# A change to a kernel

A Trainium2 kernel in raw Bass. Each change is traced through the code before it is run; then its result is given, and at the end why.

## The inputs

From the reference program:

~~~python
D_MODEL = 1024
BATCH = 1
SEQ = 256
DEPTH = 2
GRID_W = 64
CTX_LEN = 256
HEAD_DIM = 64
ATTN_WIDTH = D_MODEL // 2
N_Q_HEADS = ATTN_WIDTH // HEAD_DIM
N_KV_HEADS = 2
Q_GROUP = N_Q_HEADS // N_KV_HEADS
KV_WIDTH = N_KV_HEADS * HEAD_DIM
ATTN_SCALE = HEAD_DIM ** -0.5
Q_BLOCK = 128
ROPE_THETA = 10000.0
POOL_WINDOWS = (2, 4, 8, 16)
POOL_WIDTH = D_MODEL - ATTN_WIDTH
POOL_GROUP_DIM = POOL_WIDTH // len(POOL_WINDOWS)
IN_A_WIDTH = ATTN_WIDTH + 2 * KV_WIDTH + POOL_WIDTH
OUT_A_WIDTH = ATTN_WIDTH + POOL_WIDTH
CHUNK = 128
GMLP_WIDTH = D_MODEL
GMLP_GROUPS = 8
GMLP_GROUP_DIM = GMLP_WIDTH // GMLP_GROUPS
D_FF = 2816
N_MOD = 9
EPS = 1e-6
N_EVEN = (DEPTH + 1) // 2
N_ODD = DEPTH // 2
CHUNK_2 = 64
ROPE_BASE = 10000.0
RET_HEADS = 4
RET_DIM = 128
RET_VDIM = 128
ATT_HEADS = 8
ATT_DIM = 64
ATT_LEFT_CHUNKS = 8
REL_CLIP = 128
REL_SIZE = CHUNK_2 - 1 + REL_CLIP + 1
SB_HEADS = 16
SB_DIM = 64
SB_BLOCK = 128
N_EXPERTS = 16
N_GROUPS = 4
TOP_K = 2
D_EXPERT = 512
def setup_inputs(seed=0):
    out = dict(first_inputs(seed))
    for name, value in second_inputs(seed + 1).items():
        if name != "x":
            out[name + "_2"] = value
    return out
def setup_inputs(seed=0):
    import zlib
    import numpy as np
    out = dict(_drawn_inputs(seed))
    spreads = {}
    factors = {'qk_norm_g': 5.309,
     'norm1_g_2': 4.371,
     'att_q_norm_g_2': 5.34,
     'att_k_norm_g_2': 7.848,
     'att_rel_bias_2': 3.883}
    for name, (base, spread) in spreads.items():
        noise = np.random.default_rng([zlib.crc32(name.encode()), seed]).standard_normal(out[name].shape)
        drawn = base * np.exp(spread * noise) if base else spread * noise
        out[name] = __import__('jax').numpy.asarray(drawn.astype(out[name].dtype))
    for name, factor in factors.items():
        out[name] = (out[name] * factor).astype(out[name].dtype)
    return out
~~~

## The kernel

This version passes the check below. Parts that the changes do not touch are left out, as marked.

~~~python
from contextlib import ExitStack
import numpy as np
import concourse.bass as bass
from concourse import mybir
ALU = mybir.AluOpType
ACT = mybir.ActivationFunctionType
AX = mybir.AxisListType
F32 = mybir.dt.float32
F32R = mybir.dt.float32r
P = 128
D = 1024
KT = D // P
S = 256
TT = S // P
FF = 2816
FT = FF // P
# ... lines 17 to 21 left out
NE, NG, DE = 16, 4, 512
ET = DE // P
REL = 192
BIG = 1e30
UW = KT * 2 * P
CAP = 96
GROUP = 4
MOE_SLOTS = 5
MOE_ORDER = [(0, i) for i in range(4)]
# ... lines 31 to 33 left out
MOE_AT = {unit: _p for _p, unit in enumerate(MOE_ORDER)}
SLOTS = 4
# ... lines 36 to 185 left out
    before = np.concatenate([strict, np.ones((P, P)), strict], 1)
# ... lines 187 to 190 left out
        self.eng, self.sem, self.n = eng, sem, 0
# ... lines 192 to 198 left out
    first, end = peel, whole - tail
    if end - first < 2:
        first = end = whole
# ... lines 202 to 215 left out
def program(nc, x_in, cols_in, tabs_in, pool_w_in, w_sp_in, b_sp_in, router_in, router_b_in, rel_in,
            mod_w, mod_dual, mod_rows, up_w, down_w, lin_w, moe_w, ext_dram, out):
    with ExitStack() as ctx:
        def sb(name, shape):
            return ctx.enter_context(nc.sbuf_tensor(name, shape, F32))
        def sem(name):
            return ctx.enter_context(nc.semaphore(name))
        def rounded(name, at, shape):
            return nc.alloc_sbuf_tensor_at(name, shape, F32R, offset=at)
# ... lines 225 to 229 left out
        X = sb("X", [P, KT, 2 * S])
# ... lines 231 to 233 left out
        H_LOW, H_HIGH = h_parts[:, :, 0:S], h_parts[:, :, S:2 * S]
        G_at = -(-nc.sbuf_base // 32) * 32
# ... lines 236 to 240 left out
        CB_at = -(-nc.sbuf_base // 32) * 32
# ... lines 242 to 245 left out
        pool_w = sb("pool_w", [P, 4, P])
# ... lines 247 to 266 left out
        PS = ctx.enter_context(nc.psum_tensor("PS", [P, 8, BANK], F32))
        full = [sem(f"weights_full{s}") for s in range(SLOTS)]
        moe_full = [sem(f"moe_full{s}") for s in range(MOE_SLOTS)]
        unit_done = sem("unit_done")
# ... lines 271 to 295 left out
            sem(n) for n in ("re_scores", "re_decayed", "re_out", "re_kept"))
        sb_scores, sb_z, sb_log, sb_l, sb_sums, sb_w, sb_a, sb_out, sb_kept = (
            sem(n) for n in ("sb_scores", "sb_z", "sb_log", "sb_l", "sb_sums", "sb_w", "sb_a", "sb_out", "sb_kept"))
        ro_psum, ro_scores, ro_masks, ro_ranks, ro_listed = (
            sem(n) for n in ("ro_psum", "ro_scores", "ro_masks", "ro_ranks", "ro_listed"))
        ht_psum, ht_ready, ht_low = sem("ht_psum"), sem("ht_ready"), sem("ht_low")
        w_high, w_low = sem("w_high"), sem("w_low")
# ... lines 303 to 311 stand in the diff
        hr_ready = sem("hr_ready")
        ld_cond, scales_ready = sem("ld_cond"), sem("scales_ready")
        h_high, h_low = sem("h_high"), sem("h_low")
        stored, eps_ready = sem("stored"), sem("eps_ready")
        def tab(name):
            return tabs[:, TAB[name]]
        def col(name):
# ... lines 319 to 337 left out
        GATED_LOW = rounded("GATED_LOW", G_at + gated_at * 4, [P, 6, S])
        GATED_HIGH = rounded("GATED_HIGH", G_at + (gated_at + 6 * S) * 4, [P, 6, S])
# ... lines 340 to 373 left out
        late_at = tabs_at + TAB["cos_axial"].start * 4
        assert TAB["band"].stop - TAB["cos_axial"].start >= GROUP * KT * CAP + D + TT * GROUP * CAP + 2 * S
        WIDE = GROUP * CAP
        H0 = nc.alloc_sbuf_tensor_at("H0", [P, KT, 2 * S], F32, offset=late_at)
        H0_LOW = rounded("H0_LOW", late_at, [P, KT, 2 * S])
        W0_HIGH = [rounded(f"W0_HIGH{i}", late_at + (KT * 2 * S + i * UW) * 4, [P, UW])[:, :] for i in range(2)]
        G0_HIGH0 = rounded("G0_HIGH0", late_at + (KT * 2 * S + 2 * UW) * 4, [P, 2 * S])
        assert late_at + (KT * 2 * S + 2 * UW + 2 * S) * 4 <= b_sp_at + 8 * P * 4
        sg_parts = rounded("sg_parts", SG_at, [P, 4, BANK])
        cat_parts = rounded("cat_parts", CAT_at, [P, 4, BANK])
# ... lines 384 to 389 left out
            return cat_parts[:, 3, :] if j == 21 else (h_parts if at < 8 else H0_LOW)[:, at % 8, :]
        def ffn_high(f, n):
            return W0_HIGH[n % 2] if f == 0 else FFN_HIGH[(FFN_BUFFER0[f] + n) % 4]
        def down_tiles(ap):
            return ap.rearrange("p (d t c) -> p t d c", t=2, d=KT)
        def down0_tiles(ap, v):
            n = len(DOWN0[v])
            return ap[:, 0:n * 4 * P].rearrange("p (d t c) -> p t d c", t=n, d=4)
        HTH = rounded("HTH", CAT_at, [P, TT, D])
        HTL = (rounded("HTL0", CB_at + KT * WIDE * 4, [P, D]), rounded("HTL1", late_at + KT * WIDE * 4, [P, D]))
        HXH = (rounded("HXH0", CB_at, [P, KT * WIDE]), rounded("HXH1", G_at, [P, KT * WIDE]))
        HXL = (rounded("HXL0", late_at, [P, KT * WIDE]), rounded("HXL1", G_at + KT * WIDE * 4, [P, KT * WIDE]))
        at = 2 * KT * WIDE
        W_FLAT = [rounded(f"W_HIGH{i}", G_at + (at + i * UW) * 4, [P, UW]) for i in range(2)]
        at += 2 * UW
        GXH, GXL = (rounded(name, G_at + (at + i * ET * CAP) * 4, [P, ET * CAP]) for i, name in enumerate(("GXH", "GXL")))
# ... lines 406 to 412 stand in the diff
        def w_high_tiles(i):
            return (W_FLAT[i % 3][:, :].rearrange("p (k c) -> p k c", k=KT) if i % 3 < 2 else H_HIGH)
        PLACE_W = small[:, 26:28]
        TURN = rounded("TURN", roots_at, [P, 400])
        TURN_W = rounded("TURN_W", roots_at + 400 * 4, [P, TT, NE, 2])
        def turn_side(e, t):
            first = (e % 2) * (P + 4) + (2 if t == 0 else 0)
# ... lines 420 to 440 left out
        def _(sp):
            def load(u, g, turns, count, width, src):
                if isinstance(count, int) and UNIT0["o_in"] <= count - 1 < UNIT0["o_in"] + SLOTS:
                    count = UNIT0["moe0"] + SLOTS + 1 + O_IN_TAKES[u % SLOTS]
                wait(sp, unit_done, count - SLOTS)
                dst = ring[:, u % SLOTS, 0:width]
                if len(src.shape) == 3:
                    dst = dst.rearrange("p (d n) -> p d n", d=src.shape[1])
                sp.dma_start(dst, src).then_inc(full[u % SLOTS], 16)
            def source(w, i):
                return w[bass.ds(i, 1)].rearrange("a p n -> p (a n)")
            def stream(name, n, w, first, width=UW, peel=0):
                u0 = UNIT0[name]
                repeat(sp, n, SLOTS, lambda g, s, i: load(u0 + s, g, 1, i + (u0 + 1), width,
                                                          source(w, i + first)), peel)
            def chunk_in(n):
# ... lines 457 to 459 left out
                def put(dst, src):
                    sp.dma_start(dst, src).then_inc(rows_full[n % 4], 16)
# ... lines 462 to 491 left out
            def moe(l):
                u0 = UNIT0[f"moe{l}"]
                for p, (e, i) in enumerate(MOE_ORDER):
                    free = u0 + p - MOE_SLOTS + 1 if p >= MOE_SLOTS else u0 - SLOTS + MOE_TAKES[moe_slot(l, p)] + 1
                    sp.wait_ge(unit_done, free)
                    sp.dma_start(moe_ring[:, moe_slot(l, p), :], moe_w[6 * (NE * l + e) + i])\
                        .then_inc(moe_full[moe_slot(l, p)], 16)
            def rest_pass(l):
                sems = rest[l]
                u0 = UNIT0[f"moe{l}"]
                sp.wait_ge(ro_listed, l + 1)
                with sp.If(sp.value_load(over[0:1, 0:1], min_val=0, max_val=1) > 0):
                    sp.wait_ge(unit_done, u0 + NE * 6)
# ... lines 505 to 526 left out
            for half in range(2):
                d = slice(4 * half, 4 * half + 4)
                sp.wait_ge(x_updated, UPDATES["moe1"] - 4 + 4 * half)
                sp.dma_start(out[:, d, :], X[:, d, 0:S]).then_inc(stored, 16)
            sp.wait_ge(stored, 32)
        @block.tensor
        def _(pe):
            mm, tr = pe.matmul, pe.transpose
            def arrived(u, g=0, turns=0):
                pe.wait_ge(full[u % SLOTS], g * (16 * turns) + landed(u))
            def mod_unit(i):
# ... lines 538 to 541 left out
                last.then_inc(unit_done, 1)
# ... lines 543 to 545 left out
            def first_mods():
                u0 = UNIT0["mod"]
# ... lines 548 to 580 left out
            def sums(f, i):
                for g in PLAN[f][i]["sums"]:
                    column_sums(g)
# ... lines 584 to 603 left out
            def up0():
                pe.wait_ge(mods_ready, 1)
                first = UNIT0["up0"]
                for i in range(FT):
                    pe.wait_ge(w_low, SPLIT0["up0"] + i + 1)
                    wait(pe, g_ready, i - 1)
                    high, low = by_tile(ffn_high(0, i)), by_tile(ring_low[:, (first + i) % SLOTS, 0:UW])
                    pairs = ((high, h_parts), (high, H0_LOW), (low, h_parts))
# ... lines 612 to 628 left out
            def down0():
                pe.wait_ge(g_ready, FT - 1)
                pe.wait_ge(rows_taken, 1)
                for v, tiles in enumerate(DOWN0):
                    half, final = v // 6, v % 6 == 5
                    pe.wait_ge(w_low, SPLIT0["down0"] + v + 1)
                    high = down0_tiles(W0_HIGH[(FT + v) % 2], v)
                    low = down0_tiles(ring_low[:, (UNIT0["down0"] + v) % SLOTS, :], v)
                    def products(t, d):
# ... lines 638 to 642 left out
                        pairs = ((high, g0_high(j)), (high, g_parts[:, j, :]), (low, g0_high(j)))
                        for i, (a, b) in enumerate(pairs):
                            last = mm(PS[:, DOWN0_BANK[4 * half + d], :], a[:, t, d, :], b,
                                      start=(v % 6 + t + i == 0), stop=(final and t == len(tiles) - 1 and i == 2),
                                      skip_group_check=True)
# ... lines 648 to 668 left out
            def ffn(f):
                norm_n, first = FFNS[f][0], UNIT0[f"ffn{f}"]
                for n, (kind, i) in enumerate(FFN_UNITS):
                    pe.wait_ge(w_low, SPLIT0[f"ffn{f}"] + n + 1)
                    high, low = ffn_high(f, n), ring_low[:, (first + n) % SLOTS, 0:UW]
                    if kind == "up":
                        pe.wait_ge(g_ready, FT * f + i - 1)
                        high, low = by_tile(high), by_tile(low)
                        pairs = ((high, H_HIGH), (high, H_LOW), (low, H_HIGH))
# ... lines 678 to 692 left out
                    else:
                        high, low = down_tiles(high), down_tiles(low)
                        def products(t, d):
# ... lines 696 to 698 left out
                            pairs = ((high, GATED_HIGH), (high, GATED_LOW), (low, GATED_HIGH))
                            for p, (a, b) in enumerate(pairs):
                                last = mm(PS[:, bank, half * S:(half + 1) * S], a[:, t, d, :], b[:, at, :],
                                          start=(j + p + half == 0), stop=(j == FT - 1 and p == 2),
                                          skip_group_check=True)
# ... lines 704 to 723 left out
            def in_pairs(name, i, high):
                slot_i = (UNIT0[name] + i) % SLOTS
                if name in SPLIT0:
                    low = by_tile(ring_low[:, slot_i, 0:UW])
                    return (high, H_HIGH), (high, H_LOW), (low, H_HIGH)
                return ((slot(slot_i), H[:, :, 0:S]),)
            def lead_products(name, n):
                pairs = in_pairs(name, 0, in_high(name, 0))
                for k in range(KT):
                    (h_split if name in SPLIT0 else h_arrived)(n, k)
                    for c in range(2):
                        for j, (w, h) in enumerate(pairs):
                            last = mm(PS[:, 0, c * S:(c + 1) * S], w[:, k, c * P:(c + 1) * P], h[:, k, :],
                                      start=(k + c + j == 0), stop=(k == KT - 1 and j == len(pairs) - 1),
                                      skip_group_check=True)
                return last
            def in_products(name, i, s, dst, weights_move, at):
                pairs = in_pairs(name, i, in_high(name, i))
# ... lines 742 to 774 left out
            def out_proj(name, n):
                u0 = UNIT0[name]
# ... lines 777 to 801 left out
            def attention(which, behind_two=None):
                first = 0 if which == "a" else 16
                for r in range(11):
# ... lines 805 to 835 left out
                    if r >= 3:
# ... lines 837 to 842 left out
                        for k in range(keys):
                            for half in range(2):
# ... lines 845 to 848 left out
                                last = mm(PS[64 * half:64 * half + 64, 6 + i % 2, t * P:(t + 1) * P], v,
                                          PT[:, half, k * P:(k + 1) * P], start=(k == 0), stop=(k == keys - 1),
                                          skip_group_check=True)
                        last.then_inc(at_out, 2)
            def mixer_a():
                u0 = UNIT0["a_in"]
# ... lines 855 to 972 left out
            def moe(l):
                u0, v0, e0 = UNIT0[f"moe{l}"], SPLIT0[f"moe{l}"], NE * l
# ... lines 975 to 1000 left out
                def gather(g, d, bank):
                    for t in range(TT):
                        low = HTL[t][:, d * P:(d + 1) * P]
# ... lines 1004 to 1006 left out
                def turn_list(e):
                    words = LIST[e // GROUP % 2][:, :, e % GROUP * CAP:(e % GROUP + 1) * CAP]
                    pe.wait_ge(place_ready, e0 + e + 1)
# ... lines 1010 to 1013 left out
                def scatter(e):
                    pe.wait_ge(mo_tready, e0 + e + 1)
                    for d in range(KT):
                        if d == 0 and e < NE - 1:
                            pe.wait_ge(mo_y, 2 * (e0 + e) + 2)
                        if d % 4 == 0 and e == NE - 1:
                            pe.wait_ge(mo_y, 2 * (e0 + e) + d // 4 + 1)
                        for i, y in enumerate((YGH, YGL)):
                            last = mm(PS[:, 4 + d // 2, (d % 2) * S:(d % 2 + 1) * S], y[0:CAP, d * P:(d + 1) * P],
                                      LIST_T[0:CAP, e % 2, :], start=(e == 0 and d % 2 == 0 and i == 0),
                                      stop=(e == NE - 1 and d % 2 == 1 and i == 1), skip_group_check=True)
# ... lines 1025 to 1027 left out
                for d in range(KT):
                    if d == 4:
                        pe.wait_ge(ht_low, 4 * (l + 1))
                    if d >= 3:
                        pe.wait_ge(mo_gathered, 32 * l + d - 2)
                    gather(0, d, d % 3)
                turn_list(0)
                def unit(e, i):
                    p = MOE_AT[e, i]
                    pe.wait_ge(w_low, v0 + p + 1)
# ... lines 1038 to 1044 stand in the diff
                        pe.wait_ge(w_low, v0 + p + 1)
# ... lines 1046 to 1078 stand in the diff
                        pe.wait_ge(mo_gathered, 32 * l + KT * (group + 1) + 2 * part + 2)
                    pe.wait_ge(mo_gtready, e0 + e + 1)
                    for h in range(2):
                        high, low = unit(e, 4 + h)
                        for n in range(2):
                            for f in range(2):
                                part_g = slice((2 * h + f) * CAP, (2 * h + f + 1) * CAP)
                                cut = slice(4 * f + 2 * n, 4 * f + 2 * n + 2)
                                for i, (x, w) in enumerate(((GXH, high), (GXH, low), (GXL, high))):
                                    last = mm(PS[0:CAP, n, :].rearrange("p (a c) -> p a c", a=2), x[:, part_g],
                                              w[:, cut, :], start=(h + f + i == 0),
                                              stop=(h + f + i == 4), skip_group_check=True)
                        last.then_inc(unit_done, 1)
                def down_last():
                    e = NE - 1
                    for _ in range(7):
                        mm(PS[:, 2, 0:P], tab("ident"), tab("ident"), start=True, stop=True)
                    pe.wait_ge(mo_gtready, e0 + e + 1)
                    units = [unit(e, 4 + h) for h in range(2)]
                    for n in range(2):
                        for h, (high, low) in enumerate(units):
                            for f in range(2):
                                part_g = slice((2 * h + f) * CAP, (2 * h + f + 1) * CAP)
                                cut = slice(4 * f + 2 * n, 4 * f + 2 * n + 2)
                                for i, (x, w) in enumerate(((GXH, high), (GXH, low), (GXL, high))):
                                    last = mm(PS[0:CAP, n, :].rearrange("p (a c) -> p a c", a=2), x[:, part_g],
                                              w[:, cut, :], start=(h + f + i == 0),
                                              stop=(h + f + i == 4), skip_group_check=True)
                            if n:
                                last.then_inc(unit_done, 1)
                        if n == 0:
                            last.then_inc(y_half, 1)
                for e in range(NE):
                    group, part = e // GROUP, e % GROUP
# ... lines 1113 to 1124 stand in the diff
                    if e:
                        scatter(e - 1)
                    if group + 1 < NE // GROUP:
                        if part == 0:
                            pe.wait_ge(mo_sel, 4 * l + group + 2)
# ... lines 1130 to 1136 stand in the diff
            def rest_pass(l, spilled):
                sems = rest[l]
                with pe.If(spilled > 0):
                    pe.wait_ge(mo_y, 2 * NE * (l + 1))
                    comb = work[:, 17, :].rearrange("p (t e) -> p t e", t=TT)
                    for t in range(TT):
                        last = tr(PS[0:NE, 1, t * P:(t + 1) * P], comb[:, t, :], tab("ident"))
                    last.then_inc(sems["tpsum"], 1)
                    pe.wait_ge(sems["t"], 1)
                    for e in range(NE):
                        if e % 2 == 0 and e >= 8:
                            pe.wait_ge(sems["b"], e // 2 - 3)
                        last = mm(PS[:, e // 2 % 4, (e % 2) * S:(e % 2 + 1) * S],
                                  tabs[0:NE, TAB["ident"]][:, e:e + 1].to_broadcast([NE, P]), combT,
# ... lines 1151 to 1154 left out
                    def body(g, s, e):
# ... lines 1156 to 1165 left out
                        for h in range(2):
# ... lines 1167 to 1169 left out
                            for f in range(2):
                                for d in range(KT):
                                    last = mm(PS[:, 4 + d // 2, (d % 2) * S:(d % 2 + 1) * S],
                                              ring[:, u % SLOTS, f * D + d * P:f * D + (d + 1) * P],
                                              G[:, 4 * s + 2 * h + f, 0:S], start=False, stop=False,
                                              skip_group_check=True)
# ... lines 1176 to 1194 left out
        def _(act):
# ... lines 1196 to 1200 left out
            def norm(n):
# ... lines 1202 to 1205 left out
                for d in range(KT):
                    if n:
                        act.wait_ge(x_updated, UPDATES[before] - (KT - 1 - d) * (N // S))
                    af(squares(n, d), X[:, d, 0:N], ACT.Square).then_inc(sq_ready, 1)
# ... lines 1210 to 1221 left out
                if n == 0:
                    for i in range(N_FIRST * 2):
                        if i == N_FIRST * 2 - 1:
                            split(0, 0)
                        act.wait_ge(unit_done, UNIT0["mod"] + 2 * i + 2)
                        af(MOD_ROWS[:, i * BANK:(i + 1) * BANK], PS[:, i, :], ACT.Copy).then_inc(mod_rows_kept, 1)
# ... lines 1228 to 1247 left out
            def split_in(name, i):
# ... lines 1249 to 1251 left out
                act.wait_ge(unit_done, u - 3 if early else max(UNIT0[name], u - 1))
                af(in_high(name, i), by_tile(ring[:, u % SLOTS, 0:UW]), ACT.Copy).then_inc(w_high, 1)
            def split(f, n):
                u = UNIT0[f"ffn{f}" if f else "up0"] + n
                act.wait_ge(full[u % SLOTS], landed(u))
                if f == 0 and n > 1:
                    act.wait_ge(unit_done, u - 1)
                if f:
                    act.wait_ge(unit_done, u - 3)
                width = UW if f or n < FT else len(DOWN0[n - FT]) * 4 * P
                af(ffn_high(f, n)[:, 0:width], ring[:, u % SLOTS, 0:width], ACT.Copy).then_inc(w_high, 1)
# ... lines 1263 to 1267 left out
            def g_split(tiles):
                for j in tiles:
                    if j == 16:
                        act.wait_ge(g_ready, FT)
                    af(g0_high(j), G[:, j, :], ACT.Copy).then_inc(g_high, 1)
            def up0():
                for i in range(FT):
# ... lines 1275 to 1278 left out
                    act.wait_ge(unit_done, UNIT0["up0"] + i + 1)
                    wait(act, g_ready, i - 3)
                    af(SG[:, i % 4, :], PS[:, 2 * (i % 2), :], ACT.Silu).then_inc(silu_ready, 1)
            def ffn(f):
                def gated_high(i):
                    act.wait_ge(g_ready, FT * f + i + 1)
                    af(GATED_HIGH[:, i % 6, :], GATED[:, i % 6, :], ACT.Copy).then_inc(g_high, 1)
# ... lines 1286 to 1305 left out
            def evacuate(name, tile, unit, dst, func=ACT.Copy, scale=1.0, reverse=False):
# ... lines 1307 to 1310 left out
                if reverse:
                    dst, src = (ap.rearrange("p (b n) -> p b n", n=P) for ap in (dst, src))
# ... lines 1313 to 1339 left out
            def attention(which):
                first = 0 if which == "a" else 16
                cat0 = 0 if which == "a" else 4
                for r in range(11):
# ... lines 1344 to 1352 left out
                    if 2 <= r <= 9:
                        q = r - 2
                        W = at_width(which, q % 2)
                        for half in range(2):
# ... lines 1357 to 1359 left out
                            af(PT[:, half, 0:W], PS[:, 4 + half, 0:W], ACT.Copy).then_inc(at_tready, 1)
                    if r >= 3 and (r - 3) % 2 == 1:
                        i = (r - 3) // 2
                        act.wait_ge(at_out, first + 4 * i + 4)
                        af(CAT[:, cat0 + i, :], PS[:, 6 + i % 2, 0:S], ACT.Copy).then_inc(at_kept, 1)
            def mixer_a():
# ... lines 1366 to 1380 left out
                for c in range(2):
                    af(A_POOLED[:, 2 * c:2 * c + 2, :], PS[:, 4 + c, :].rearrange("p (g n) -> p g n", g=2),
                       ACT.Copy).then_inc(pool_ready, 1)
# ... lines 1384 to 1394 left out
            def mixer_e():
# ... lines 1396 to 1405 left out
                for c in range(2):
                    act.wait_ge(re_out, 2 * c + 2)
                    af(E_T[:, c * BANK:(c + 1) * BANK], PS[:, 4 + c, :], ACT.Copy).then_inc(re_kept, 1)
# ... lines 1409 to 1412 left out
            def mixer_o():
# ... lines 1414 to 1417 left out
                for s in range(22):
# ... lines 1419 to 1433 left out
                    if s >= 6 and s % 2 == 0:
                        tile = (s - 6) // 2
                        act.wait_ge(sb_out, 2 * tile + 2)
                        af(CAT[:, tile, :], PS[:, 4 + tile % 2, 0:S], ACT.Copy).then_inc(sb_kept, 1)
            def moe(l):
                u0, e0 = UNIT0[f"moe{l}"], NE * l
# ... lines 1440 to 1446 left out
                def split(p):
                    if p >= 6 * NE:
                        return
                    act.wait_ge(moe_full[moe_slot(l, p)], moe_landed(l, p))
                    act.wait_ge(unit_done, u0 + p - 2 if p >= 3 else u0)
                    af(w_high_tiles(p), by_tile(moe_ring[:, moe_slot(l, p), :]), ACT.Copy).then_inc(w_high, 1)
                def gathered(g, d, bank):
                    act.wait_ge(mo_gpsum, 32 * l + KT * g + d + 1)
                    af(HXH[g % 2][:, d * WIDE:(d + 1) * WIDE], PS[:, bank, 0:WIDE], ACT.Copy).then_inc(mo_ghigh, 1)
                def listed(e):
                    act.wait_ge(mo_tpsum, e0 + e + 1)
                    rest_w = small[0:CAP, 28 + e % 2:29 + e % 2]
                    line(af(rest_w, PS[0:CAP, 3, P + 1:P + 2], ACT.Copy))
                    turned_list = PS[0:CAP, 3, 0:2 * (P + 2)].rearrange("p (t n) -> p t n", t=TT)[:, :, 0:P]
                    af(LIST_T[0:CAP, e % 2, :].rearrange("p (t n) -> p t n", t=TT), turned_list, ACT.Copy)
                    line.wait()
                    af(PLACE_W[0:CAP, e % 2:e % 2 + 1], PS[0:CAP, 3, P:P + 1], ACT.Identity, bias=rest_w)\
                        .then_inc(mo_tready, 1)
                def outputs(e):
                    act.wait_ge(mo_tready, e0 + e + 1)
                    for n in range(2):
                        if e == NE - 1 and n == 0:
                            act.wait_ge(y_half, l + 1)
                        else:
                            act.wait_ge(unit_done, u0 + MOE_AT[e, 5] + 1)
# ... lines 1472 to 1485 stand in the diff
                if l == 0:
                    for b in range(2):
                        af(TURN[:, b * (P + 4) + 2:b * (P + 4) + 2 + P], tab("ident"), ACT.Copy)
                for d in range(KT):
                    gathered(0, d, d % 3)
                listed(0)
                for e in range(NE):
                    group, part = e // GROUP, e % GROUP
# ... lines 1494 to 1496 left out
                    split(MOE_AT[e, 0] + 3)
                    gate(e, 1)
                    split(MOE_AT[e, 1] + 3)
                    if e:
                        split(MOE_AT[e - 1, 4] + 3)
                        listed(e)
                        outputs(e - 1)
                        split(MOE_AT[e - 1, 5] + 3)
# ... lines 1505 to 1518 left out
            def rest_pass(l, spilled):
                sems = rest[l]
                with act.If(spilled > 0):
                    act.wait_ge(sems["tpsum"], 1)
                    af(combT, PS[0:NE, 1, 0:S], ACT.Copy).then_inc(sems["t"], 1)
# ... lines 1524 to 1527 left out
                    def body(g, s, e):
                        for f in range(ET):
                            act.wait_ge(sems["unit"], e * 6 + (f + 1))
                            wait(act, sems["weighted"], e * 4 + (f - 3))
                            af(SG[:, f, 0:S], PS[:, f, 0:S], ACT.Silu).then_inc(sems["silu"], 1)
                    repeat(act, NE, 2, body, peel=1)
            act.dma_start(cols[:, :], cols_in).then_inc(ld_cols, 16)
            act.dma_start(X[:, :, :], x_in).then_inc(ld_first, 16)
            for dst, src in ((tabs[:, 0:EARLY], tabs_in[:, 0:EARLY]), (rel[:, :], rel_in),
                             (router_w[:, :, :], router_in), (router_b[:, :, :], router_b_in)):
                act.dma_start(dst, src).then_inc(ld_rest, 16)
# ... lines 1539 to 1542 left out
            af(cond[:, :, :].rearrange("p k c -> p (k c)"), col("c"), ACT.Silu).then_inc(cond_ready, 1)
            act.wait_ge(ld_cond, 64)
            af(cond_rows[:, :, :], cond_raw[:, :, :], ACT.Silu).then_inc(cond_ready, 1)
# ... lines 1546 to 1569 left out
        def _(pool):
# ... lines 1571 to 1577 left out
            pool.wait_ge(unit_done, UNIT0["a_in"])
            for dst, src in ((tabs[:, EARLY:NTABS], tabs_in[:, EARLY:NTABS]), (pool_w[:, :, :], pool_w_in),
                             (w_sp[:, :, :], w_sp_in), (b_sp[:, :, :], b_sp_in)):
                pool.dma_start(dst, src).then_inc(ld_late, 16)
# ... lines 1582 to 1586 left out
        def _(dve):
            line = Line(dve, dve_line)
            tt, ts, stt = dve.tensor_tensor, dve.tensor_scalar, dve.scalar_tensor_tensor
            def take_mods():
# ... lines 1591 to 1595 left out
                tt(M[:, 0:n, 1], src[:, :, 1], bias, ALU.add).then_inc(mods_ready, 1)
# ... lines 1597 to 1609 left out
            def norm0():
                for d in range(1, KT):
# ... lines 1612 to 1614 left out
                    tt(G[:, 0, :], G[:, 0, :], G[:, d, :], ALU.add).then_inc(sq_summed, 1)
# ... lines 1616 to 1623 left out
                for d in range(KT):
                    tt(H0[:, d, :], X[:, d, :], PS[:, 7, :], ALU.mult).then_inc(xn_ready, 1)
# ... lines 1626 to 1637 left out
                def low(d):
# ... lines 1639 to 1645 left out
            def norm(n):
# ... lines 1647 to 1650 left out
                def low(d):
# ... lines 1652 to 1670 left out
            def split(f, n):
                u = UNIT0[f"ffn{f}" if f else "up0"] + n
                dve.wait_ge(w_high, SPLIT0[f"ffn{f}" if f else "up0"] + n + 1)
                width = UW if f or n < FT else len(DOWN0[n - FT]) * 4 * P
                tt(ring_low[:, u % SLOTS, 0:width], ring[:, u % SLOTS, 0:width], ffn_high(f, n)[:, 0:width], ALU.subtract)\
                    .then_inc(w_low, 1)
# ... lines 1677 to 1864 left out
            def mixer_c():
# ... lines 1866 to 1869 left out
                for t in range(TT):
                    ts(C_V[:, t, :], C_V[:, t, :], small[:, 20 + t:21 + t], None, ALU.mult).then_inc(v_ready, 1)
# ... lines 1872 to 1879 left out
                dve.tensor_tensor(CAT[:, :, :], C_T[:, :, :], C_U[:, :, :], ALU.mult).then_inc(cat_ready, 1)
# ... lines 1881 to 1900 left out
            def mixer_o():
                split_in("o_in", range(1, 12))
                for s in range(18):
                    if s < 16:
# ... lines 1905 to 1907 left out
                        tt(o_work("z", s), PS[:, s % 2, 0:384], tab("after"), ALU.add).then_inc(sb_z, 1)
                    if 1 <= s <= 16:
                        h = s - 1
                        dve.wait_ge(sb_log, h + 1)
                        stt(out=o_work("l", h), in0=o_work("z", h), scalar=0.0, in1=o_work("l", h), op0=ALU.max,
                            op1=ALU.add).then_inc(sb_l, 1)
                    if s >= 2:
                        h = s - 2
                        dve.wait_ge(sb_sums, h + 1)
                        tt(o_work("z", h), o_work("z", h), PS[:, 2 + h % 2, 0:384], ALU.subtract).then_inc(sb_w, 1)
                add_out("o_out", 192, 2, 9)
            def route(l, lists):
# ... lines 1920 to 1954 left out
                tt(w(16), w(16), w(18), ALU.add).then_inc(ro_masks, 1)
                def turned_low(c):
                    n = slice((c % 2) * BANK, (c % 2 + 1) * BANK)
                    dve.wait_ge(ht_ready, 4 * l + c + 1)
                    tt(HTL[c // 2][:, n], PS[:, 4 + c, :], HTH[:, c // 2, n], ALU.subtract).then_inc(ht_low, 1)
# ... lines 1960 to 1975 left out
                tt(w(17), w(17), w(22), ALU.mult).then_inc(ro_listed, 1)
# ... lines 1977 to 1979 left out
            def moe(l):
                u0, v0, e0 = UNIT0[f"moe{l}"], SPLIT0[f"moe{l}"], NE * l
                def lists(g):
                    if g >= 2:
                        dve.wait_ge(mo_tpsum, e0 + GROUP * (g - 1))
# ... lines 1985 to 1992 left out
                def split(p):
                    if p >= 6 * NE:
                        return
                    dve.wait_ge(w_high, v0 + p + 1)
                    tt(by_tile(moe_low[:, moe_slot(l, p), :]), by_tile(moe_ring[:, moe_slot(l, p), :]), w_high_tiles(p),
                       ALU.subtract).then_inc(w_low, 1)
                def place(e):
                    if e0 + e >= 2:
                        dve.wait_ge(mo_tpsum, e0 + e - 1)
                    dve.tensor_copy(turn_weights(e), TURN_W[:, :, e, :]).then_inc(place_ready, 1)
                def gathered(g, d, bank):
                    dve.wait_ge(mo_ghigh, 32 * l + KT * g + d + 1)
                    w = slice(d * WIDE, (d + 1) * WIDE)
                    tt(HXL[g % 2][:, w], PS[:, bank, 0:WIDE], HXH[g % 2][:, w], ALU.subtract).then_inc(mo_gathered, 1)
                def outputs(e):
                    for n in range(2):
                        dve.wait_ge(mo_yhigh, 2 * (e0 + e) + n + 1)
# ... lines 2010 to 2025 stand in the diff
                for p in range(3):
# ... lines 2027 to 2051 stand in the diff
                    if part == 3:
                        split(MOE_AT[e, 3] + 3)
                turned(NE - 1)
                spilled = dve.value_load(over[0:1, 0:1], min_val=0, max_val=1)
                outputs(NE - 1)
                rest_pass(l, spilled)
                for d in range(KT):
                    if d % 2 == 0:
                        dve.wait_ge(y_psum, 4 * l + d // 2 + 1)
                    stt(out=X[:, d, 0:S], in0=PS[:, 4 + d // 2, (d % 2) * S:(d % 2 + 1) * S],
                        scalar=mod_col(144 + 48 * l, 5, d, 0), in1=X[:, d, 0:S], op0=ALU.mult, op1=ALU.add)\
# ... lines 2063 to 2065 left out
            def rest_pass(l, spilled):
                sems = rest[l]
                with dve.If(spilled > 0):
                    def body(g, s, e):
                        for f in range(ET):
                            dve.wait_ge(sems["silu"], e * 4 + (f + 1))
                            tt(SG[:, f, S:2 * S], SG[:, f, 0:S], row(CB, e), ALU.mult).then_inc(sems["weighted"], 1)
# ... lines 2073 to 2103 left out
def pairs_of(gate, up):
    m = gate.shape[-1]
    both = np.stack([gate, up], 1).reshape(KT, P, 2, m // P, P)
# ... lines 2107 to 2162 left out
~~~

## The check

Each version is built for the chip and then run in the instruction-level simulator with its race detector on. The run must end, and the outputs must be finite and agree with the reference within bounds. A version can fail by a data race, a semaphore race, a deadlock, NaN or inf, wrong values, a read of memory that it has not written, or a refusal by the build. The simulator fills memory that was never written with NaN and refuses most reads of bytes that still belong to an earlier tile.

## Change 1, to the kernel above

~~~diff
--- before.py
+++ after.py
@@ -303,9 +303,9 @@
         mo_sel, mo_gpsum, mo_ghigh, mo_gathered, mo_tpsum, mo_tready, mo_silu, mo_g = (
             sem(n) for n in ("mo_sel", "mo_gpsum", "mo_ghigh", "mo_gathered", "mo_tpsum", "mo_tready",
                              "mo_silu", "mo_g"))
-        place_ready = sem("place_ready")
-        mo_gtpsum, mo_gthigh, mo_gtready, mo_yhigh, mo_y = (
-            sem(n) for n in ("mo_gtpsum", "mo_gthigh", "mo_gtready", "mo_yhigh", "mo_y"))
+        place_ready, mo_sums = sem("place_ready"), sem("mo_sums")
+        mo_gthigh, mo_gtready, mo_yhigh, mo_y = (
+            sem(n) for n in ("mo_gthigh", "mo_gtready", "mo_yhigh", "mo_y"))
         y_psum, y_half = sem("y_psum"), sem("y_half")
         rest = [{n: sem(f"rest{l}_{n}") for n in ("full0", "full1", "full2", "full3", "unit", "tpsum", "t",
                                                   "bpsum", "b", "silu", "weighted", "g")} for l in range(2)]
@@ -406,7 +406,13 @@
         assert at + 2 * ET * CAP <= FT * 2 * S
         YGH, YGL = rounded("YGH", w_sp_at, [P, D]), rounded("YGL", b_sp_at, [P, D])
         sg_flat = SG[:, :, :].rearrange("p a b -> p (a b)")
-        GATE, GT = sg_flat[:, 0:DE], sg_flat[:, DE:2 * DE]
+        SUMS = pool_w[:, :, :].rearrange("p a b -> p (a b)")[:, 0:4 * CAP].rearrange("p (u c n) -> p u c n", u=2, c=2)
+        GT = sg_flat[:, 0:2 * ET * CAP].rearrange("p (e n) -> p e n", e=2)
+        pair_step = (late_at - CB_at) // 4
+        HX = (rounded("HX0", CB_at, [P, 2, pair_step]), rounded("HX1", G_at, [P, 2, KT * WIDE]))
+        def halves(f):
+            both = PS[:, 2 + f % 2, :].rearrange("p (c n) -> p c n", c=2)
+            return both[:, :, 0:CAP], both[:, :, CAP:2 * CAP]
         list_at = (SG_at + 2 * DE * 4, late_at + (KT * WIDE + D) * 4)
         LIST = [rounded(f"LIST{i}", at, [P, TT, WIDE]) for i, at in enumerate(list_at)]
         LIST_T = rounded("LIST_T", list_at[1] + TT * WIDE * 4, [P, 2, S])
@@ -1038,7 +1044,7 @@
                     return w_high_tiles(p), by_tile(moe_low[:, moe_slot(l, p), :])
                 def gate_up(e, f):
                     group, part = e // GROUP, e % GROUP
-                    XH, XL = HXH[group % 2], HXL[group % 2]
+                    XH = HXH[group % 2]
                     p = MOE_AT[e, f]
                     high, low = w_high_tiles(p), by_tile(moe_low[:, moe_slot(l, p), :])
                     if p:
@@ -1046,33 +1052,34 @@
                     else:
                         pe.wait_ge(w_high, v0 + 1)
                     if 4 * (e0 + e) + f >= 2:
-                        pe.wait_ge(mo_g, 4 * (e0 + e) + f - 1)
+                        pe.wait_ge(mo_sums, 4 * (e0 + e) + f - 1)
                     if f == (3 if e else 1):
                         pe.wait_ge(mo_tready, e0 + e + 1)
-                    for k in range(KT):
-                        if part == 0 and f == 0 and k >= KT - 2:
+                    def slots(k):
+                        return slice(k * WIDE + part * CAP, k * WIDE + (part + 1) * CAP)
+                    def by_high(c, k):
+                        if part == 0 and f == 0 and c == 0 and k >= KT - 2:
                             pe.wait_ge(mo_gathered, 32 * l + KT * group + k + 1)
-                        x = slice(k * WIDE + part * CAP, k * WIDE + (part + 1) * CAP)
-                        pairs = ((XH, high), (XH, low), (XL, high)) if p else ((XH, high), (XL, high))
-                        for i, (a, w) in enumerate(pairs):
-                            last = mm(PS[0:CAP, 2 + f % 2, 0:S], a[:, x], w[:, k, :],
-                                      start=(k + i == 0), stop=(k + i == KT + 1), skip_group_check=True)
-                    if p == 0:
+                        dst = PS[:, 2 + f % 2, c * S:c * S + 2 * CAP].rearrange("p (a n) -> p a n", a=2)
+                        return mm(dst, high[:, k, c * P:(c + 1) * P], HX[group % 2][:, :, slots(k)], start=(k + c == 0),
+                                  stop=False, skip_group_check=True)
+                    def by_low(c, k):
+                        return mm(PS[:, 2 + f % 2, c * S:c * S + CAP], low[:, k, c * P:(c + 1) * P], XH[:, slots(k)],
+                                  start=False, stop=(k == KT - 1), skip_group_check=True)
+                    if p:
+                        for c in range(2):
+                            for k in range(KT):
+                                by_high(c, k)
+                                last = by_low(c, k)
+                    else:
+                        for c in range(2):
+                            for k in range(KT):
+                                by_high(c, k)
                         pe.wait_ge(w_low, v0 + 1)
-                        for k in range(KT):
-                            x = slice(k * WIDE, k * WIDE + CAP)
-                            last = mm(PS[0:CAP, 2, 0:S], XH[:, x], low[:, k, :], start=False, stop=(k == KT - 1),
-                                      skip_group_check=True)
+                        for c in range(2):
+                            for k in range(KT):
+                                last = by_low(c, k)
                     last.then_inc(unit_done, 1)
-                def turn_products(e):
-                    pe.wait_ge(mo_g, 4 * (e0 + e) + 4)
-                    group, part = e // GROUP, e % GROUP
-                    if group + 1 < NE // GROUP:
-                        pe.wait_ge(mo_gathered, 32 * l + KT * (group + 1) + 2 * part + 1)
-                    for f in range(ET):
-                        last = tr(PS[:, 0, f * CAP:(f + 1) * CAP], GT[0:CAP, f * P:(f + 1) * P],
-                                  tab("ident")[0:CAP, 0:CAP])
-                    last.then_inc(mo_gtpsum, 1)
                 def down_products(e):
                     group, part = e // GROUP, e % GROUP
                     if group + 1 < NE // GROUP:
@@ -1113,12 +1120,10 @@
                     if part == 0:
                         pe.wait_ge(mo_gathered, 32 * l + KT * (group + 1) - 2)
                     gate_up(e, 0)
-                    if e:
-                        turn_products(e - 1)
                     gate_up(e, 1)
                     if e:
                         down_products(e - 1)
-                        pe.wait_ge(mo_g, 4 * (e0 + e) + 2)
+                        pe.wait_ge(mo_sums, 4 * (e0 + e) + 2)
                         turn_list(e)
                     gate_up(e, 2)
                     gate_up(e, 3)
@@ -1130,7 +1135,6 @@
                         gather(group + 1, 2 * part, 0)
                         gather(group + 1, 2 * part + 1, 1)
                 spilled = pe.value_load(over[0:1, 0:1], min_val=0, max_val=1)
-                turn_products(NE - 1)
                 down_last()
                 rest_pass(l, spilled)
                 scatter(NE - 1)
@@ -1472,14 +1476,11 @@
                         af(YGH[0:CAP, n * BANK:(n + 1) * BANK], PS[0:CAP, n, :], ACT.Copy,
                            scale=PLACE_W[0:CAP, e % 2:e % 2 + 1]).then_inc(mo_yhigh, 1)
                 def gate(e, f):
-                    act.wait_ge(unit_done, u0 + MOE_AT[e, f] + 1)
-                    if 4 * (e0 + e) + f >= 4:
-                        act.wait_ge(mo_g, 4 * (e0 + e) + f - 3)
-                    af(GATE[0:CAP, f * P:(f + 1) * P], PS[0:CAP, 2 + f % 2, 0:P], ACT.Silu)\
-                        .then_inc(mo_silu, 1)
+                    act.wait_ge(mo_sums, 4 * (e0 + e) + f + 1)
+                    af(SUMS[:, f % 2, 0, :], SUMS[:, f % 2, 0, :], ACT.Silu).then_inc(mo_silu, 1)
                 def turned(e):
-                    act.wait_ge(mo_gtpsum, e0 + e + 1)
-                    af(GXH[:, :], PS[:, 0, 0:ET * CAP], ACT.Copy).then_inc(mo_gthigh, 1)
+                    act.wait_ge(mo_g, 4 * (e0 + e) + 4)
+                    af(GXH[:, :], GT[:, e % 2, :], ACT.Copy).then_inc(mo_gthigh, 1)
                 split(0)
                 split(1)
                 split(2)
@@ -2010,16 +2011,18 @@
                         w = slice(n * BANK, (n + 1) * BANK)
                         stt(out=YGL[0:CAP, w], in0=PS[0:CAP, n, :], scalar=PLACE_W[0:CAP, e % 2:e % 2 + 1],
                             in1=YGH[0:CAP, w], op0=ALU.mult, op1=ALU.subtract).then_inc(mo_y, 1)
+                def sums(e, f):
+                    dve.wait_ge(unit_done, u0 + MOE_AT[e, f] + 1)
+                    with_high, with_rest = halves(f)
+                    tt(SUMS[:, f % 2, :, :], with_high, with_rest, ALU.add).then_inc(mo_sums, 1)
                 def gated(e, f):
                     dve.wait_ge(mo_silu, 4 * (e0 + e) + f + 1)
-                    w = slice(f * P, (f + 1) * P)
-                    if f == 0 and e0 + e:
-                        dve.wait_ge(mo_gtpsum, e0 + e)
-                    tt(GT[0:CAP, w], GATE[0:CAP, w], PS[0:CAP, 2 + f % 2, P:2 * P], ALU.mult)\
+                    tt(GT[:, e % 2, f * CAP:(f + 1) * CAP], SUMS[:, f % 2, 0, :], SUMS[:, f % 2, 1, :], ALU.mult)\
                         .then_inc(mo_g, 1)
                 def turned(e):
                     dve.wait_ge(mo_gthigh, e0 + e + 1)
-                    tt(GXL[:, :], PS[:, 0, 0:ET * CAP], GXH[:, :], ALU.subtract).then_inc(mo_gtready, 1)
+                    dve.wait_ge(mo_g, 4 * (e0 + e) + 4)
+                    tt(GXL[:, :], GT[:, e % 2, :], GXH[:, :], ALU.subtract).then_inc(mo_gtready, 1)
                 place(0)
                 for d in range(KT):
                     gathered(0, d, d % 3)
@@ -2027,25 +2030,29 @@
                     split(p)
                 for e in range(NE):
                     group, part = e // GROUP, e % GROUP
-                    gated(e, 0)
+                    sums(e, 0)
                     if e:
                         turned(e - 1)
                     split(MOE_AT[e, 0] + 3)
+                    gated(e, 0)
                     if e + 1 < NE:
                         place(e + 1)
+                    sums(e, 1)
+                    split(MOE_AT[e, 1] + 3)
                     gated(e, 1)
-                    split(MOE_AT[e, 1] + 3)
                     if e:
                         split(MOE_AT[e - 1, 4] + 3)
                         outputs(e - 1)
                         split(MOE_AT[e - 1, 5] + 3)
                     if part == 0 and group + 1 < NE // GROUP:
                         lists(group + 1)
+                    sums(e, 2)
+                    split(MOE_AT[e, 2] + 3)
                     gated(e, 2)
-                    split(MOE_AT[e, 2] + 3)
-                    gated(e, 3)
+                    sums(e, 3)
                     if part < 3:
                         split(MOE_AT[e, 3] + 3)
+                    gated(e, 3)
                     if group + 1 < NE // GROUP:
                         gathered(group + 1, 2 * part, 0)
                         gathered(group + 1, 2 * part + 1, 1)
~~~

### Trace

1. The diff, in order.
 - Semaphores: `mo_gtpsum` goes, `mo_sums` comes.
 - Buffers: `GATE` goes. `GT` becomes [P, 2, 384] in SG, `SUMS` lies over `pool_w`, `HX` pairs the high and low token parts, and `halves` views bank 2 + f%2.
 - PE `gate_up`: weights become stationary and tokens moving. Its bank wait moves from `mo_g` to `mo_sums`. `turn_products` and all its calls go, and `turn_list` waits on `mo_sums`.
 - ACT: `gate` works in place on `SUMS`, and `turned` reads `GT`.
 - DVE: `sums` is new, `gated` and `turned` read SBUF, and the loop is reordered.

2. Space and shapes. `SUMS` takes 4·96 = 384 of the 512 words of `pool_w`. `GT` takes 2·4·96 = 768 words, below `LIST0`, which starts at word 1024 of SG. WIDE = 384 and KT·WIDE = 3072. `HX1` row 0 starts at `G_at` (HXH1) and row 1 at +3072 words (HXL1). `HX0` row 1 starts at `CB_at + pair_step*4 = late_at`, which is HXL0. The addresses match the writers. The numeric value of `pair_step` rests on left-out lines.

3. Matmul output. For c = 0, `dst` covers columns 0:192 of the bank, and for c = 1 columns 256:448. Both lie inside 512 fp32. `by_low` adds to 0:96 or 256:352. `start=(k + c == 0)` clears the bank's bits once. The c = 1 columns then find clear bits and overwrite. `dst` takes all 128 partitions, so each quadrant is covered. With p = 0 the low products come after all high ones, with the same sums. `halves` yields 0:96 and 96:192 of each c, so the total is high·XH + low·XH + high·XL. The arithmetic closes.

4. `SUMS` order. `sums(e,f)` waits for the unit and increments `mo_sums` to 4(e0+e)+f+1. ACT waits for that exact value and increments `mo_silu`, and `gated` waits for the same count. At e = 0, f = 0 the values are 1, 1, 1. At e = 7, f = 2 with l = 0 they are 31, 31, 31. At e = 15, f = 3 they are 64. The in-order DVE trip puts `gated(e,f-2)` before `sums(e,f)`, and the ACT round trip also covers the read of the up half. This closes. The earlier readers of `pool_w` in mixer A stand in left-out lines.

5. `GT` order. DVE `turned` waits for `mo_g` at 4(e0+e)+4 itself, so its same-engine read is covered. ACT's read of `GT[:, e%2]` is finished through `mo_gthigh`, which DVE awaits before `gated(e+2, 0)`. `GXH` is overwritten by ACT `turned(e)` after the outputs of e-1. The exact ACT position is left out, but the data wait is printed.

6. The operands of the new DVE add: `tt(SUMS[...], with_high, with_rest, ALU.add)` has both inputs in PSUM. The Trainium skill (PSUM) says a VectorE instruction may take at most one tensor input there, that the second is read as zeros, and that no error is reported. On the chip that drops high·XL. Whether the builder refuses the form or the simulator models the zeros is not shown. It is a real fault, with an uncertain manner of showing.

7. Banks 2 and 3 under the new waits. `gate_up(e,f)` waits `mo_sums` ≥ 4(e0+e)+f-1. For (7,2) that is 29, which is `sums(7,0)`, the last reader of bank 2. For (7,1) it is 28, `sums(6,3)`, bank 3. `turn_list(7)` writes bank 3 after `mo_sums` ≥ 30, `sums(7,1)`, and `gate_up(7,3)` then awaits `mo_tready`. All of these close.

8. Banks 0 and 1. The removed `turn_products` awaited `mo_gathered` up to +2·part+1 for bank 0. `down_products` awaits +2·part+2, which covers both gather banks. With no transpose left in bank 0, nothing else needed the removed wait there.

9. The removed block also held `pe.wait_ge(mo_g, 4 * (e0 + e) + 4)`, and at the tail it stood directly before `down_last()`. Which accesses leaned on it? `down_last` begins with seven `mm(PS[:, 2, 0:P], tab("ident"), tab("ident"), start=True, stop=True)`, all before its `mo_gtready` wait. These write bank 2 on all partitions. Before the change `mo_g` = 64 (l = 0) proved that DVE had finished every read of banks 2 and 3.

10. After the change the last reader of bank 2 is `sums(15,2)`, which makes `mo_sums` 63. The PE waits after `gate_up(15,2)`, in order, are these:
 - `gate_up(15,3)`: `w_low` for its unit, `mo_sums` ≥ 60+3-1 = 62, and `mo_tready` ≥ 16.
 - `scatter(14)`: `mo_tready` ≥ 15 and `mo_y` ≥ 30.
 - Group 3 has no next group, so no gather wait applies.
 - `value_load(over)`, then the seven matmuls.

11. Does any of those waits imply 63? The value 62 is `sums(15,1)`. `mo_y` = 30 comes from `outputs(14)`, which DVE issues before `sums(e, 2)` in trip 15. `mo_tready` 16 comes from `listed(15)` on ACT, fed by `turn_list(15)`, which was issued before `gate_up(15,2)`. The `w_low` increment for unit (15,3) must be checked against the DVE splits. The middle of `MOE_ORDER` is left out. Unit (15,3) follows (14,5) and (15,2) under the use order of the PE, and `split(MOE_AT[14,4]+3)` then reaches it. That split also precedes `sums(15,2)`. None of the waits orders the read.

12. So DVE reading `PS[:, 2, ...]` in `sums(15,2)` and PE writing `PS[:, 2, 0:128]` are unordered. The columns overlap: with_high for c = 0 is 0:96 and with_rest is 96:192. The bank and quadrants are the same as well, where the Trainium skill (PSUM) asks for a semaphore guard by bank × quadrant. PE being in order does not help, since the reader is on another engine. In layer 1 the same gap stands between 63 and 62, offset by 64.

13. Deadlock, checked briefly. In trip e, DVE `sums(e,0)` needs unit (e,0), and PE needs only older sums. `turned(e-1)` needs `gated(e-1,3)`, already issued, and ACT `turned`. `down_products(e-1)` awaits `mo_gtready` while DVE reaches `turned(e-1)` right after `sums(e,0)`. No cycle appears in the printed lines.

14. Weighing. The bank 2 overlap at the tail has no ordering on any schedule, and a detector that goes by ordering would report it in layer 0, before outputs are compared. The two-PSUM-input add could bring a build refusal or a loss of precision, but the cited rule speaks of silence, not an error. The forecast is a data race between the filler matmuls of `down_last` and `sums(15,2)`.

Verdict before the run: it fails with a data race (chance of passing: 6 in 100).

### Result

The version was refused by the build.

~~~text
AssertionError: tensor_tensor: in0 and in1 cannot both be in PSUM; an instruction reads at most one non-scalar input from PSUM (copy one to SBUF first)
  line 1587, in program: @block.vector
  line 2103, in _: moe(0)
  line 2033, in moe: sums(e, 0)
  line 2017, in sums: tt(SUMS[:, f % 2, :, :], with_high, with_rest, ALU.add).then_inc(mo_sums, 1)
~~~

## Trying a fix

Step 6 found the refused form: `in0` and `in1` in the message are `with_high` and `with_rest`, both PSUM views from `halves`, added on line 2017 from `sums(e, 0)` on line 2033. One must pass through SBUF. Steps 9 to 12 add an unguarded bank 2 at `down_last`; its fillers need `sums(15,2)`.

~~~diff
--- before.py
+++ after.py
@@ -1099,4 +1099,5 @@
                 def down_last():
                     e = NE - 1
+                    pe.wait_ge(mo_sums, 4 * (e0 + e) + 3)
                     for _ in range(7):
                         mm(PS[:, 2, 0:P], tab("ident"), tab("ident"), start=True, stop=True)
@@ -2015,5 +2016,7 @@
                     dve.wait_ge(unit_done, u0 + MOE_AT[e, f] + 1)
                     with_high, with_rest = halves(f)
-                    tt(SUMS[:, f % 2, :, :], with_high, with_rest, ALU.add).then_inc(mo_sums, 1)
+                    line(dve.tensor_copy(SUMS[:, f % 2, :, :], with_high))
+                    line.wait()
+                    tt(SUMS[:, f % 2, :, :], SUMS[:, f % 2, :, :], with_rest, ALU.add).then_inc(mo_sums, 1)
                 def gated(e, f):
                     dve.wait_ge(mo_silu, 4 * (e0 + e) + f + 1)
~~~

Each instruction of `sums` now reads one PSUM tensor, and `line.wait()` orders the add after the copy. `mo_sums` still rises once per unit, so its counts stand. The new wait asks for 63 in layer 0 and 127 in layer 1, which `sums(15,2)` supplies without needing `down_last`. The copy overwrites a half that `gated(e,f-2)` has already read. Left-out lines remain a risk: the body of `Line`, other uses of `pool_w`, and the order on ACT. A pass is likelier than not. Chance of passing: 77 in 100.

The patched version read memory that it had not written, or went out of bounds.

~~~text
RuntimeError: Attempt to read data for sbuf tensor HX0_82 (id: 64) accessed memory that's potentially conflicting with
  - HXH0_72 (line 224, 
~~~

### A second try, on top of the first

The `sums` refusal is gone, so the first try cured it; a fault that it hid now shows. The message, cut after `HXH0_72 (line 224,`, refuses a read of `HX0`. The two `gathered` routines write token parts through `HXH` and `HXL`. The change laid `HX` over the same bytes, and `by_high` reads `HX[group % 2][:, :, slots(k)]`, although nothing writes through `HX`. Those bytes still belong to `HXH0` and, in row 1, to `HXL0`; `HX1` repeats the slip over `HXH1` and `HXL1`. Reads must use the tensors that were written. Writing through `HX0` would leave one operand spanning a gap that also holds `HTL0`. Two matmuls, from `HXH` and `HXL`, keep stationary weights, moving tokens, both column ranges and `sums`, so only the overlay goes.

~~~diff
--- before.py
+++ after.py
@@ -409,6 +409,4 @@
         SUMS = pool_w[:, :, :].rearrange("p a b -> p (a b)")[:, 0:4 * CAP].rearrange("p (u c n) -> p u c n", u=2, c=2)
         GT = sg_flat[:, 0:2 * ET * CAP].rearrange("p (e n) -> p e n", e=2)
-        pair_step = (late_at - CB_at) // 4
-        HX = (rounded("HX0", CB_at, [P, 2, pair_step]), rounded("HX1", G_at, [P, 2, KT * WIDE]))
         def halves(f):
             both = PS[:, 2 + f % 2, :].rearrange("p (c n) -> p c n", c=2)
@@ -1045,5 +1043,5 @@
                 def gate_up(e, f):
                     group, part = e // GROUP, e % GROUP
-                    XH = HXH[group % 2]
+                    XH, XL = HXH[group % 2], HXL[group % 2]
                     p = MOE_AT[e, f]
                     high, low = w_high_tiles(p), by_tile(moe_low[:, moe_slot(l, p), :])
@@ -1061,7 +1059,7 @@
                         if part == 0 and f == 0 and c == 0 and k >= KT - 2:
                             pe.wait_ge(mo_gathered, 32 * l + KT * group + k + 1)
-                        dst = PS[:, 2 + f % 2, c * S:c * S + 2 * CAP].rearrange("p (a n) -> p a n", a=2)
-                        return mm(dst, high[:, k, c * P:(c + 1) * P], HX[group % 2][:, :, slots(k)], start=(k + c == 0),
-                                  stop=False, skip_group_check=True)
+                        for a, x in enumerate((XH, XL)):
+                            mm(PS[:, 2 + f % 2, c * S + a * CAP:c * S + (a + 1) * CAP], high[:, k, c * P:(c + 1) * P],
+                               x[:, slots(k)], start=(k + c + a == 0), stop=False, skip_group_check=True)
                     def by_low(c, k):
                         return mm(PS[:, 2 + f % 2, c * S:c * S + CAP], low[:, k, c * P:(c + 1) * P], XH[:, slots(k)],
~~~

Every token read now uses the tensor that `gathered` wrote. Only the first matmul of a unit has `start`, so the `XL` columns and the c = 1 columns find clear bits and overwrite; `halves` sees the same 0:96 and 96:192 ranges. Semaphore counts are unchanged. What remains is whatever the early stop hid: the `SUMS` and `GT` traffic, the bank 2 wait and left-out order on ACT. The printed order closes there, so a pass is likely. Chance of passing: 82 in 100.

The patched version passed the check.

The run confirms the two repairs together, though not on a chip. The build refusal is cured. The second patch only quiets the check: by the addresses of step 2, `HX` named the same bytes that `gathered` writes through `HXH` and `HXL`, and the two matmuls form the same products from them. The bank 2 wait was not tested alone. The first try's "One must pass through SBUF" is too strong, since a single-input sum over one PSUM view also meets the limit. Nor is it true that "only the overlay goes": the one matmul over paired high and low tokens goes too.

## Why change 1 failed

Two rules decide. The first is the builder's limit of one non-scalar PSUM input per instruction, which the Trainium skill (PSUM) also states for VectorE. Before the change, `gated` kept to it by multiplying `GATE` in SBUF by one PSUM view.

The second is the check's own: the simulator refuses most reads of bytes that still belong to an earlier tile, this matmul operand's among them. Equal addresses do not meet it. Before the change `gate_up` read `HXH` and `HXL`, the tensors that both `gathered` routines write, so writer and reader shared a name.

The filler matmuls on bank 2 belong to neither message.

On a chip. The build refuses this version, so no program exists and nothing reaches a chip.

The trace in hindsight. Step 6 found the first cause and called it "a real fault, with an uncertain manner of showing". Step 14 ranked it below the bank 2 overlap because the skill page speaks of silence. That page describes the silicon here; the message shows that the builder refuses the form. The illegal operands stand in a call that every build traces, and a refusal comes before any race can be detected.

Step 2 missed the second fault. It compared the addresses of `HX` with those of the writers, found that "The addresses match the writers", and stopped, although the check states that most reads of bytes that still belong to an earlier tile are refused. It had the overlay in hand and did not ask which tensor had written it.

The bank 2 gap of steps 9 to 12 is likely real, but no run showed it. `sums(15,2)` makes `mo_sums` 63, and the printed PE waits on that semaphore reach 62 before `mm(PS[:, 2, 0:P], ...)`. The patched version waits for 63 there. Step 11 leaned on the left-out middle of `MOE_ORDER`, so its "None of the waits orders the read" is firmer than its evidence.

To carry over. When a change moves a VectorE instruction onto matmul results, check that at most one of its tensor inputs is in PSUM. When it reads written bytes through a new tensor laid over them, check which tensor wrote them, not the addresses alone. Rank an operand that breaks a stated engine rule, in a call every build traces, above a race that only a run could show.
